# A change to a kernel

A Trainium2 kernel in Tile. Each change is traced through the code before it is run; then its result is given, and at the end why.

## The inputs

From the reference program:

~~~python
D_MODEL = 1024
BATCH = 1
SEQ = 512
DEPTH = 2
N_A_LAYERS = DEPTH // 2
N_B_LAYERS = DEPTH - N_A_LAYERS
HEAD_DIM = 64
EPS = 1e-6
ROPE_THETA = 10000.0
MLSTM_HEADS = 4
MLSTM_DV = (3 * D_MODEL // 4) // MLSTM_HEADS
MLSTM_DQK = MLSTM_DV // 2
MLSTM_QK_W = MLSTM_HEADS * MLSTM_DQK
MLSTM_V_W = MLSTM_HEADS * MLSTM_DV
MLSTM_CHUNK = 64
GATE_SOFTCAP = 15.0
M_INIT = -1e30
SWA_Q_HEADS = (3 * D_MODEL // 4) // HEAD_DIM
SWA_KV_HEADS = 4
SWA_Q_W = SWA_Q_HEADS * HEAD_DIM
SWA_KV_W = SWA_KV_HEADS * HEAD_DIM
SWA_WINDOW = 128
MEM_TOKENS = 256
MEM_HEADS = 4
MEM_HEAD_DIM = (D_MODEL // 4) // MEM_HEADS
MEM_W = MEM_HEADS * MEM_HEAD_DIM
A_IN_W = 2 * MLSTM_QK_W + 2 * MLSTM_V_W + 2 * MLSTM_HEADS + MEM_W
B_IN_W = SWA_Q_W + MEM_W
MIX_W = MLSTM_V_W + MEM_W
D_FF = ((8 * D_MODEL // 3 + 255) // 256) * 256
CHUNK = 64
Q_BLOCK = 128
N_MIXERS = 2
HEAD_DIM_2 = 128
N_MEM = 256
MEM_WIDTH = MEM_HEADS * HEAD_DIM_2
MIX_WIDTH = 2 * D_MODEL
CONV_WIDTH = MIX_WIDTH - MEM_WIDTH
def setup_inputs(seed=0):
    out = dict(first_inputs(seed))
    for name, value in second_inputs(seed + 1).items():
        if name != "x":
            out[name + "_2"] = value
    return out
def setup_inputs(seed=0):
    import zlib
    import numpy as np
    out = dict(_drawn_inputs(seed))
    spreads = {}
    factors = {'sinks_b': 6.921,
     'mem_ln_g_2': 7.032,
     'mem_ln_b_2': 8.0,
     'a_conv_b_2': 8.0,
     'a_ln_g_2': 6.067,
     'a_ln_b_2': 8.0,
     'a_post_b_2': 3.908,
     'b_w_mkv_2': 4.938,
     'b_post_b_2': 5.681}
    for name, (base, spread) in spreads.items():
        noise = np.random.default_rng([zlib.crc32(name.encode()), seed]).standard_normal(out[name].shape)
        drawn = base * np.exp(spread * noise) if base else spread * noise
        out[name] = __import__('jax').numpy.asarray(drawn.astype(out[name].dtype))
    for name, factor in factors.items():
        out[name] = (out[name] * factor).astype(out[name].dtype)
    return out
~~~

## The kernel

This version passes the check below. Parts that the changes do not touch are left out, as marked.

~~~python
import math
from contextlib import ExitStack
import numpy as np
import concourse.bass as bass
import concourse.tile as tile
from concourse import mybir
import concourse._compat as _compat
def _warn_once_fixed(msg, *args, **kwargs):
    kwargs.pop("level", None)
_compat.warn_once_per_call_stack = _warn_once_fixed
_compat.log.warn_once_per_call_stack = _warn_once_fixed
F32 = mybir.dt.float32
F32R = mybir.dt.float32r
I32 = mybir.dt.int32
U8 = mybir.dt.uint8
BF = mybir.dt.bfloat16
AF = mybir.ActivationFunctionType
OP = mybir.AluOpType
AX = mybir.AxisListType
PSUM = bass.MemoryType.PSUM
D = 1024
T = 512
NT = 4
DFF = 2816
EPS = 1e-6
LN_EPS = 1e-5
NEG = -1e30
ALPHA = 4 ** 0.25
POOL = "pool"
class Net:
    def __init__(self, es, tc, a, out, nquad=15):
        self.tc, self.nc, self.a, self.out = tc, tc.nc, a, out
        E = es.enter_context
        self.const = E(tc.tile_pool(name="const", bufs=1))
        self.quadp = E(tc.tile_pool(name="quad", bufs=nquad))
        self.st = E(tc.tile_pool(name="st", bufs=5))
        self.sm = E(tc.tile_pool(name="sm", bufs=4))
        self.mmp = E(tc.tile_pool(name="mm", bufs=4, space=PSUM))
        self.ph = None
        self.uid = 0
    def phase(self, **bufs):
        self.endphase()
        self.ph = ExitStack()
        cv = bufs.pop("cv", 0)
        self.bufs = bufs
        self.wk = self.ph.enter_context(self.tc.tile_pool(name=self.name("wk"), bufs=1, reuse_waits="tile"))
        self.cvp = None
        if cv:
            self.cvp = self.ph.enter_context(
                self.tc.tile_pool(name=self.name("cv"), bufs=cv, space=PSUM, reuse_waits="tile"))
        self.axp = self.ph.enter_context(
            self.tc.tile_pool(name=self.name("ax"), bufs=4 - cv, space=PSUM, reuse_waits="tile"))
    def endphase(self):
        if self.ph is not None:
            self.ph.close()
            self.ph = None
    def name(self, s):
        self.uid += 1
        return f"{s}_{self.uid}"
    def quad(self, dt=F32, name="q"):
        return self.quadp.tile([128, 4, 512], dt, name=self.name(name), tag="q")
    def flat(self, name="q"):
        return self.quad(name=name).rearrange("p a b -> p (a b)")
    def bank(self):
        return self.axp.tile([128, 512], F32, name=self.name("ax"), tag="ax")
    def cv(self):
        return self.cvp.tile([128, 512], F32, name=self.name("cv"), tag="cv") if self.cvp else self.bank()
    def mm(self):
        return self.mmp.tile([128, 512], F32, name=self.name("mm"), tag="mm")
    def w(self, tag, n=512, dt=F32, name=None):
        return self.wk.tile([128, n], dt, name=self.name(name or tag), tag=tag, bufs=self.bufs.get(tag, 1))
    def t4(self, name="t4"):
        return self.w("t4", 1024, name=name)
    def t2(self, name="t2"):
        return self.w("t2", 512, name=name)
    def s(self, n=1, dt=F32, tag="s"):
        return self.sm.tile([128, n], dt, name=self.name("s"), tag=f"{tag}{n}", bufs=1 if tag in ("ss", "lnst") else 4)
    def fmaj(self, nblk, name):
        n = (nblk + 3) // 4
        h = [self.quad(F32R, name + "h") for _ in range(n)]
        l = [self.quad(F32R, name + "l") for _ in range(n)]
        return [(h[k // 4][:, k % 4], l[k // 4][:, k % 4]) for k in range(nblk)], h, l
    def split(self, hi, lo, src, eng=None):
        self.nc.scalar.activation(hi, src, AF.Copy)
        (eng or self.nc.vector).tensor_sub(lo, src, hi.bitcast(F32))
    def unit(self, w, k0, nk, segs, gain=None, rows=None):
        nc = self.nc
        n = sum(l for _, l in segs)
        raw = self.st.tile([128, nk, n], F32, name=self.name("raw"), tag="raw", bufs=2)
# ... lines 90 to 99 left out
        h = self.st.tile([128, nk, n], F32R, name=self.name("wh"), tag="wh")
        lo = self.st.tile([128, nk, n], F32R, name=self.name("wl"), tag="wl")
        if gain is None:
            self.split(h, lo, raw)
        elif gain is POOL:
            nc.scalar.activation(h, raw, AF.Copy)
            nc.gpsimd.tensor_sub(lo, raw, h.bitcast(F32))
        else:
            for i in range(nk):
                g = gain[:, k0 + i:k0 + i + 1]
                nc.scalar.activation(h[:, i], raw[:, i], AF.Copy, scale=g)
                nc.vector.scalar_tensor_tensor(lo[:, i], raw[:, i], g, h[:, i].bitcast(F32),
                                               op0=OP.mult, op1=OP.subtract)
        return [(k0 + i, h[:, i], lo[:, i]) for i in range(nk)]
    def units(self, w, ks, segs, gain=None, rows=None):
        n = sum(l for _, l in segs)
        per = max(1, 1024 // n)
        per = 2 if per > 2 and n > 256 else per
        i = 0
        while i < len(ks):
            nk = 1
            while nk < per and i + nk < len(ks) and ks[i + nk] == ks[i] + nk:
                nk += 1
            yield self.unit(w, ks[i], nk, segs, gain, rows)
            i += nk
    def mm3(self, ps, ah, al, bh, bl, start, stop, **kw):
        m = self.nc.tensor.matmul
        m(ps, lhsT=ah, rhs=bh, start=start, stop=False, **kw)
        m(ps, lhsT=ah, rhs=bl, start=False, stop=False, **kw)
        m(ps, lhsT=al, rhs=bh, start=False, stop=stop, **kw)
    def proj_t(self, hT, w, segs, evac, ks=None, gain=None, rows=None, tiles=range(NT), pool=None, by_tile=False):
        n = sum(l for _, l in segs)
        ks = list(range(len(hT))) if ks is None else ks
        if by_tile:
            got = list(self.units(w, ks, segs, gain, rows))
            for t in tiles:
                ps = (pool or self.mm)()
                s = slice(t * 128, (t + 1) * 128)
                for U in got:
                    for k, wh, wl in U:
                        h, l = hT[k]
                        self.mm3(ps[:, :n], h[:, s], l[:, s], wh, wl, k == ks[0], k == ks[-1])
                evac(t, ps[:, :n])
            return
        ps = {t: (pool or self.mm)() for t in tiles}
        for U in self.units(w, ks, segs, gain, rows):
            for t in tiles:
                s = slice(t * 128, (t + 1) * 128)
                for k, wh, wl in U:
                    h, l = hT[k]
                    self.mm3(ps[t][:, :n], h[:, s], l[:, s], wh, wl, k == ks[0], k == ks[-1])
        for t in tiles:
            evac(t, ps[t][:, :n])
    def proj_f(self, hT, w, segs, blocks, evac, gain=None, ntok=T, halves=False, pool=None):
        ks = list(range(len(hT)))
        ps = [(pool or self.mm)() for _ in blocks]
        got = []
        for h0, hn in ([(0, ntok // 2), (ntok // 2, ntok // 2)] if halves else [(0, ntok)]):
            for u in (list(got) if h0 else self.units(w, ks, segs, gain)):
                if not h0:
                    got.append(u)
                for b, (c0, cn) in enumerate(blocks):
                    for k, wh, wl in u:
                        h, l = hT[k]
                        self.mm3(ps[b][:cn, h0:h0 + hn], wh[:, c0:c0 + cn], wl[:, c0:c0 + cn],
                                 h[:, h0:h0 + hn], l[:, h0:h0 + hn],
                                 k == ks[0] and h0 == 0, k == ks[-1], skip_group_check=halves)
        for b, (c0, cn) in enumerate(blocks):
            evac(b, ps[b][:cn, :ntok])
    def transpose(self, out, in_):
        n = in_.shape[0]
        return self.nc.tensor.transpose(out, in_, self.ident[:n, :n])
    def copyto(self, out, scale=None):
        return lambda b, ps: self.nc.scalar.activation(out(b), ps, AF.Copy, scale=1.0 if scale is None else scale)
    def rstd_neg(self, parts, n, div, eps=EPS):
        v = self.nc.vector
# ... lines 176 to 192 left out
    def neg(self, y):
        o = self.s(y.shape[-1])
        self.nc.vector.tensor_scalar(o, y, -1.0, None, op0=OP.mult)
        return o
    def sumsq(self, src, j=None, o=None):
        n = src.shape[-1]
        o = self.s(1) if o is None else o
        j = self.w("junk", 512, BF) if j is None else j
        self.nc.scalar.activation(j[:, :n], src, AF.Square, accum_out=o)
        return o
    def rowb(self, dst, row):
        self.nc.sync.dma_start(out=dst, in_=row.unsqueeze(0).broadcast_to([128, row.shape[0]]))
    def setup(self):
        nc, a, C = self.nc, self.a, self.const
        v = nc.vector
        self.x = [C.tile([128, 1024], F32, name=f"x{t}") for t in range(NT)]
# ... lines 209 to 211 left out
        self.ident = C.tile([128, 128], F32, name="ident")
# ... lines 213 to 215 left out
        at = 0
        for nm in ("g_mix_pre", "g_ffn_pre", "g_mem", "g_kv", "a_ln_g_2", "a_ln_b_2", "a_conv_b_2"):
            ap = a[nm]
            if len(ap.shape) == 1:
# ... lines 220 to 224 left out
        self.cols = C.tile([128, 128], F32, name="cols")
        ps = self.bank()
        self.transpose(ps[:, :at], rows[:at])
        nc.scalar.activation(self.cols[:, :at], ps[:, :at], AF.Copy)
        with self.tc.issue_after(first.ins):
            self.zero = C.tile([128, 1], F32, name="zero")
            v.memset(self.zero, 0.0)
            self.one = C.tile([128, 1], F32, name="one")
            v.memset(self.one, 1.0)
        return first
    def diff(self):
        jp = self.t2("jp").bitcast(I32)[:, :128]
        self.nc.gpsimd.iota(jp, pattern=[[1, 128]], base=0, channel_multiplier=-1)
        return jp
    def mask(self, jp, op, scale=None, dt=F32):
        m = self.w(self.name("mask"), 128, dt)
        if scale is None:
            self.nc.vector.tensor_scalar(m, jp, 0.0, None, op0=op)
        else:
            self.nc.vector.tensor_scalar(m, jp, 0.0, scale, op0=op, op1=OP.mult)
        return m
    def gcol(self, nm, l=0, per=8):
        at, nr = self.col[nm]
        return self.cols[:, at + l * per:at + (l + 1) * per]
    def rope_tables(self):
# ... lines 250 to 261 left out
        BIG = 12582912.0
# ... lines 263 to 276 left out
    def to_fmaj(self, src, dsts_h, dsts_l, t, nblk=8):
        s = slice(t * 128, (t + 1) * 128)
        for i in range(0, nblk, 4):
            n = min(4, nblk - i)
            ps = self.bank()
            for k in range(n):
                self.transpose(ps[:, k * 128:(k + 1) * 128], src[:, (i + k) * 128:(i + k + 1) * 128])
            self.split(dsts_h[i // 4][:, :n, s], dsts_l[i // 4][:, :n, s],
                       ps[:, :n * 128].rearrange("p (k n) -> p k n", k=n))
    def prenorm(self, t, hh, hl, xn=None):
        src = self.x[t]
        xn = self.t4("xn") if xn is None else xn
        ss = self.sumsq(src, xn)
        y = self.rstd_neg(ss, 1, D)
        self.nc.vector.tensor_scalar(xn, src, y, -1.0, op0=OP.mult, op1=OP.mult)
        self.to_fmaj(xn, hh, hl, t)
    def out_proj(self, mix, w, ks, tail, done, rows=None, grow=None, ln=None, gain=None, head=0):
# ... lines 294 to 304 left out
        held = {t: [] for t in range(NT)}
        def piece(t, i, c0, c1, ps, keep=None):
            x = self.x[t][:, c0:c1]
            if ln is None:
                self.sumsq(ps, o=ss[:, t, i:i + 1])
                keep = ps if keep is None else keep
                v.tensor_mul(keep, ps, gb[:, c0:c1])
                held[t].append((c0, c1, keep))
            else:
                v.scalar_tensor_tensor(x, x, ALPHA, ps, op0=OP.mult, op1=OP.add)
                v.bn_stats(ss[:, t, i * 6:i * 6 + 6], x)
        def finish(t):
# ... lines 317 to 321 left out
            else:
                mv = self.s(2)
                v.bn_aggr(mv, ss[:, t])
                v.scalar_tensor_tensor(x, x, mv[:, 0:1], lg, op0=OP.subtract, op1=OP.mult)
                yp = self.neg(self.rstd_neg(mv[:, 1:2], 1, 1, LN_EPS))
                v.scalar_tensor_tensor(x, x, yp, lb, op0=OP.mult, op1=OP.add)
            done(t)
        def run(c0, n, ks_, dst, gain=None):
            for U in self.units(w, ks_, [(c0, n)], gain, rows):
                for t in range(NT):
                    s = slice(t * 128, (t + 1) * 128)
                    for k, wh, wl in U:
                        h, l = mix[k]
                        self.mm3(dst[t], h[:, s], l[:, s], wh, wl, k == ks[0] and t in first[c0], k == ks[-1],
                                 skip_group_check=True)
        first = {0: range(NT), 512: (0, 2), D - tail: (0, 1)}
        if tail == 512:
            self.proj_t(mix, w, [(0, 512)], lambda t, ps: piece(t, 0, 0, 512, ps), ks=ks, rows=rows, gain=gain,
                        by_tile=True)
        else:
            nB = 512 - tail
            mixb = self.t4("mixb") if ln is None else None
            A = [self.mm() for _ in range(NT)]
# ... lines 345 to 347 left out
            B = [bk[t // 2][:, (t % 2) * 256:(t % 2) * 256 + nB] for t in range(NT)]
# ... lines 349 to 367 left out
        def last(t):
            if tail == 512:
                ck[t] = self.bank()
            s = slice(t * 128, (t + 1) * 128)
            for U in got:
                for k, wh, wl in U:
                    h, l = mix[k]
                    self.mm3(ck[t], h[:, s], l[:, s], wh, wl, k == ks[0] and (t < 2 or tail == 512), k == ks[-1],
                             skip_group_check=True)
        last(0)
        for t in range(NT):
# ... lines 379 to 382 left out
    def ffn(self, l, hT, done):
        nc, v, a = self.nc, self.nc.vector, self.a
        hid = [self.quad(F32R, "hid") for _ in range(11)]
        part = lambda b: hid[b // 4][:, b % 4]
        H = [(part(b), part(22 + b)) for b in range(22)]
        g = self.gcol("g_ffn_pre", l)
        w = a["w_ffn_in"][l]
        for j in range(11):
            got = {}
            def ev(b, ps):
                got[b] = ps
# ... lines 394 to 401 left out
    def mem_norm(self, src="mem", norm=None):
        nc = self.nc
        mh, ml = self.quad(F32R, "memh"), self.quad(F32R, "meml")
        mh = mh.rearrange("p a b -> p (a b)").rearrange("p (k n) -> p k n", k=8)
        ml = ml.rearrange("p a b -> p (a b)").rearrange("p (k n) -> p k n", k=8)
        for t in range(2):
            m = self.t4("mem")
            nc.sync.dma_start(out=m, in_=self.a[src][0, t * 128:(t + 1) * 128])
            if norm is None:
                ss = self.sumsq(m, self.t2("memj").bitcast(BF))
                y = self.rstd_neg(ss, 1, D)
                nc.vector.tensor_scalar(m, m, y, -1.0, op0=OP.mult, op1=OP.mult)
            else:
                norm(m)
            for i in range(0, 8, 4):
                ps = self.bank()
                for k in range(4):
                    self.transpose(ps[:, k * 128:(k + 1) * 128], m[:, (i + k) * 128:(i + k + 1) * 128])
                s = slice(t * 128, (t + 1) * 128)
                self.split(mh[:, i:i + 4, s], ml[:, i:i + 4, s], ps.rearrange("p (k n) -> p k n", k=4))
        return [(mh[:, k], ml[:, k]) for k in range(8)]
    def mem_kv(self, mT, w, gain, mk, mv, pool=None):
        mk = mk.rearrange("p (b n) -> p b n", b=2)
        mv = mv.rearrange("p (b n) -> p b n", b=2)
        self.proj_f(mT, w, [(0, 256)], [(0, 128), (128, 128)], self.copyto(lambda b: mk[:, b]), gain=gain, ntok=256,
                    pool=pool or self.bank)
        self.proj_t(mT, w, [(256, 256)], self.copyto(lambda t: mv[:, t]), gain=gain, tiles=range(2),
                    pool=pool or self.bank)
        return mk, mv
    def softmax_rows(self, ps, P, scale, nh, nk):
        nc, v = self.nc, self.nc.vector
        st = self.s(4 * nh, tag="sx").rearrange("p (i h) -> p i h", i=4)
        v.tensor_reduce(st[:, 0], ps, axis=AX.X, op=OP.max)
        v.tensor_scalar(st[:, 1], st[:, 0], -scale, None, op0=OP.mult)
        for h in range(nh):
            nc.scalar.activation(P[:, h], ps[:, h], AF.Exp, bias=st[:, 1, h:h + 1], scale=scale,
                                 accum_out=st[:, 2, h:h + 1])
        v.reciprocal(st[:, 3], st[:, 2])
        for h in range(nh):
            v.tensor_scalar(P[:, h], P[:, h], st[:, 3, h:h + 1], None, op0=OP.mult)
    def mem_attn(self, mq, mk, mv, out, wide):
        nc, v = self.nc, self.nc.vector
        sl = [slice(t * 128, (t + 1) * 128) for t in range(NT)]
        buf = {}
        def scores(t):
            q = self.flat("mP")
            P = q[:, :1024].rearrange("p (h n) -> p h n", h=4)
            buf[t] = P, q[:, 1024:].rearrange("p (c h n) -> p c h n", c=2, h=4)
            for i in range(2):
                ps = self.bank()
                for b in range(2):
                    if wide:
                        lhsT, rhs = mq[:, 2 * b + i, sl[t]], mk[:, 2 * b + i]
                    else:
                        r = slice(i * 64, (i + 1) * 64)
                        lhsT, rhs = mq[r, b, sl[t]], mk[r, b]
                    nc.tensor.matmul(ps[:, b * 256:(b + 1) * 256], lhsT=lhsT, rhs=rhs, start=True, stop=True)
                self.softmax_rows(ps.rearrange("p (h n) -> p h n", h=2), P[:, i::2], 128 ** -0.5 if wide else 0.125,
                                  2, 256)
        def values(t):
            P, pT = buf.pop(t)
            for c in range(2):
                ps = self.bank()
                for h in range(4):
                    self.transpose(ps[:, h * 128:(h + 1) * 128], P[:, h, c * 128:(c + 1) * 128])
                nc.scalar.activation(pT[:, c], ps.rearrange("p (h n) -> p h n", h=4), AF.Copy)
            ps = self.bank()
            for h in range(4):
                if wide:
                    o, vs = ps[:, h * 128:(h + 1) * 128], slice(h * 128, (h + 1) * 128)
                else:
                    i, b = h % 2, h // 2
                    o, vs = ps[i * 64:(i + 1) * 64, b * 128:(b + 1) * 128], slice(h * 64, (h + 1) * 64)
                for c in range(2):
                    nc.tensor.matmul(o, lhsT=mv[:, c, vs], rhs=pT[:, c, h], start=c == 0, stop=c == 1)
            nb = 4 if wide else 2
            out(t, ps[:, :nb * 128].rearrange("p (b n) -> p b n", b=nb))
        scores(0)
        for t in range(NT):
            if t + 1 < NT:
                scores(t + 1)
            values(t)
    def layer_a(self, hT):
        nc, v, a = self.nc, self.nc.vector, self.a
        g = self.gcol("g_mix_pre", 0)
        w = a["w_in_a"][0]
        goq = self.flat("go")
        otail = [goq[:, t * 256:(t + 1) * 256] for t in range(NT)]
        gx = self.t4("gx").rearrange("p (t c s e) -> p t c s e", t=NT, c=2, s=4)
        nc.gpsimd.memset(gx, 0.0)
        bg = self.const.tile([128, 8], F32, name="bg")
        nc.scalar.dma_start(out=bg, in_=a["b_gates_a"].broadcast_to([128, 8]))
        four = lambda ap: ap.rearrange("p (c h) -> p c h", c=2).unsqueeze(2).broadcast_to([128, 2, 4, 4])
        def ev_g(t, ps):
            v.tensor_copy(gx[:, t, :, :, :4], four(ps[:, 256:264]))
            v.tensor_add(gx[:, t, :, :, :4], gx[:, t, :, :, :4], four(bg))
            nc.scalar.activation(otail[t], ps[:, :256], AF.Tanh, scale=0.5)
        self.proj_t(hT, w, [(2048, 264)], ev_g, gain=g)
        mT = self.mem_norm()
        mk, mv = self.mem_kv(mT, a["w_mem_kv"][0], self.gcol("g_mem", 0), goq[:, 1024:1536], goq[:, 1536:])
        gr = self.quad(name="gates")
        ig, lf, m, row = (gr[:, i] for i in range(4))
        for c, dst in ((0, ig), (1, lf)):
            ps = self.bank()
            for t in range(NT):
                self.transpose(ps[:, t * 128:(t + 1) * 128], gx[:, t, c])
            nc.scalar.activation(dst, ps, AF.Tanh, scale=1.0 / 15.0)
        v.tensor_scalar(ig, ig, 15.0, None, op0=OP.mult)
        nc.scalar.activation(lf, lf, AF.Exp, scale=-15.0)
        nc.scalar.activation(lf, lf, AF.Ln, bias=1.0)
        v.tensor_scalar(lf, lf, -1.0, None, op0=OP.mult)
        v.tensor_tensor_scan(m, lf, ig, NEG, op0=OP.add, op1=OP.max)
        for S in range(1, 4):
            v.memset(lf[32 * S:32 * S + 32, :128 * S], 0.0)
        v.tensor_tensor_scan(row, lf, self.zero.to_broadcast([128, 512]), 0.0, op0=OP.add, op1=OP.add)
        v.tensor_sub(ig, ig, row)
        v.tensor_sub(row, row, m)
        cols = self.const.tile([128, 4, 4], F32, name="mcols")
        em = self.const.tile([128, 16], F32, name="em")
        for src in (ig, m):
            ps = self.bank()
            for S in range(4):
                self.transpose(ps[:, S * 128:(S + 1) * 128], src[:, S * 128:(S + 1) * 128])
            if src is ig:
                for S in range(4):
                    v.tensor_copy(cols[:, S], ps[:, S * 128 + 32 * S:S * 128 + 32 * S + 4])
            else:
                nc.scalar.activation(em.rearrange("p (t h) -> p t h", t=4),
                                     ps.rearrange("p (t n) -> p t n", t=4)[:, :, :4], AF.Exp, scale=-1.0)
        qT, kT = self.quad(name="qT"), self.quad(name="kT")
        hb = [(h * 96, 96) for h in range(4)]
        self.proj_f(hT, w, [(0, 384)], hb, self.copyto(lambda b: qT[:96, b]), gain=g)
        self.proj_f(hT, w, [(384, 384)], hb,
                    lambda b, ps: v.tensor_scalar(kT[:96, b], ps, 96 ** -0.5, None, op0=OP.mult), gain=g)
        pq = [self.flat("pt") for _ in range(3)]
        upneg = self.mask(self.diff(), OP.is_lt, NEG)
        def pt(h, S):
            if S == 0:
                return pq[0][:, h * 512:(h + 1) * 512]
            if S == 1:
                return pq[1][:, h * 512:h * 512 + 384]
            if S == 3:
                return pq[1][:, h * 512 + 384:h * 512 + 512]
            return pq[2][:, h * 256:(h + 1) * 256]
        for h in range(4):
            for S in range(4):
                n = 512 - 128 * S
                pw, W = self.bank(), pt(h, S)
                nc.tensor.matmul(pw[:, :n], lhsT=self.ident[:, 32 * S + h:32 * S + h + 1].to_broadcast([128, 128]),
                                 rhs=row[:, S * 128:], start=True, stop=False, skip_group_check=True)
                nc.tensor.matmul(pw[:, :128], lhsT=self.ident, rhs=upneg, start=False, stop=True,
                                 skip_group_check=True)
                nc.scalar.activation(W, pw[:, :n], AF.Exp, bias=cols[:, S, h:h + 1])
                pc = self.bank()
                nc.tensor.matmul(pc[:, :n], lhsT=kT[:96, h, S * 128:(S + 1) * 128], rhs=qT[:96, h, S * 128:],
                                 start=True, stop=True)
                v.tensor_mul(W, W, pc[:, :n])
        mqq = pq[2][:, 1024:].rearrange("p (b n) -> p b n", b=2)
        self.proj_f(hT, w, [(2312, 256)], [(0, 128), (128, 128)], self.copyto(lambda b: mqq[:, b]), gain=g)
        mh1, ml1 = self.quad(F32R, "mixh"), self.quad(F32R, "mixl")
        sl = [slice(t * 128, (t + 1) * 128) for t in range(NT)]
        self.mem_attn(mqq, mk, mv, lambda t, ps: self.split(mh1[:, 2:4, sl[t]], ml1[:, 2:4, sl[t]], ps), False)
        vq = [self.flat("v") for _ in range(2)]
        vx = [vq[t // 2][:, (t % 2) * 776:(t % 2 + 1) * 776].rearrange("p (h e) -> p h e", h=4) for t in range(NT)]
        for t in range(NT):
            nc.gpsimd.memset(vx[t][:, :, 192:194], 1.0)
        def ev_v0(t, ps):
            nc.scalar.activation(vx[t][:, 0:2, :192], ps[:, :384].rearrange("p (h e) -> p h e", h=2), AF.Copy)
            v.tensor_copy(vx[t][:, 2, :128], ps[:, 384:512])
        def ev_v1(t, ps):
            v.tensor_copy(vx[t][:, 2, 128:192], ps[:, :64])
            nc.scalar.activation(vx[t][:, 3, :192], ps[:, 64:256], AF.Copy)
        self.proj_t(hT, w, [(768, 512)], ev_v0, gain=g)
        self.proj_t(hT, w, [(1280, 256)], ev_v1, gain=g)
        hq = [self.flat("hn") for _ in range(2)]
        hn = [hq[t // 2][:, (t % 2) * 768:(t % 2 + 1) * 768] for t in range(NT)]
        gh = self.t4("gh")[:, :768]
        self.rowb(gh, a["g_mlstm_out"][0])
        v.tensor_scalar(gh, gh, 0.5, None, op0=OP.mult)
        for t in range(NT):
            bk = [self.bank() for _ in range(2)]
            ss, dn = self.s(4, tag="h"), self.s(4, tag="h")
            for h in range(4):
                o = bk[h // 2][:, (h % 2) * 256:(h % 2) * 256 + 194]
                for S in range(t + 1):
                    nc.tensor.matmul(o, lhsT=pt(h, S)[:, (t - S) * 128:(t - S + 1) * 128], rhs=vx[S][:, h],
                                     start=S == 0, stop=S == t)
                nc.scalar.activation(self.w("junk", 512, BF)[:, :192], o[:, :192], AF.Square, accum_out=ss[:, h:h + 1])
            for i in range(2):
                nc.scalar.activation(dn[:, 2 * i:2 * i + 2], bk[i].rearrange("p (h e) -> p h e", h=2)[:, :, 192], AF.Abs)
            v.tensor_max(dn, dn, em[:, t * 4:t * 4 + 4])
            r = self.s(4)
            v.reciprocal(r, dn)
            r2 = self.s(4)
            v.tensor_mul(r2, r, r)
# ... lines 597 to 606 left out
        def ev_o(t, ps):
            if t == 0:
                box.extend([self.quad(F32R, "mixh"), self.quad(F32R, "mixl")])
            o = self.w("ev")
            nc.scalar.activation(o, ps, AF.Tanh, scale=0.5)
            v.scalar_tensor_tensor(hn[t][:, :512], o, 1.0, hn[t][:, :512], op0=OP.add, op1=OP.mult)
            self.to_fmaj(hn[t], [box[0], mh1], [box[1], ml1], t, 6)
        self.proj_t(hT, w, [(1536, 512)], ev_o, gain=g)
        H, L = [box[0], mh1], [box[1], ml1]
        return [(H[k // 4][:, k % 4], L[k // 4][:, k % 4]) for k in range(8)]
    def rope(self, out, ps, t, nh, pair=1):
# ... lines 618 to 622 left out
        b = w.rearrange("p (j g c f) -> p g j c f", g=pair, j=n, c=2)
        tb = lambda tab: tab[:, t].unsqueeze(1).unsqueeze(1).broadcast_to([128, pair, n, 32])
        for c in range(2):
            v.tensor_mul(o[:, :, :, c], p[:, :, :, c], tb(self.ctab))
        for c in range(2):
            v.tensor_mul(b[:, :, :, c], p[:, :, :, 1 - c], tb(self.stab))
        half = lambda ap, c: ap.rearrange("p (h c f) -> p h c f", c=2, f=32)[:, :, c]
        v.tensor_sub(half(out, 0), half(out, 0), half(w, 0))
        v.tensor_add(half(out, 1), half(out, 1), half(w, 1))
    def layer_b(self, hT):
        nc, v, a = self.nc, self.nc.vector, self.a
        sl = [slice(t * 128, (t + 1) * 128) for t in range(NT)]
        kq = self.flat("kTb")
        vb = kq[:, 1024:].rearrange("p (t n) -> p t n", t=4)
        kT = kq[:, :1024].rearrange("p (b n) -> p b n", b=2)
        def ev_kv(t, ps):
            k = self.w("ev", name="k")[:, :256]
            self.rope(k, ps[:, :256], t, 4)
            nc.scalar.activation(vb[:, t], ps[:, 256:], AF.Copy)
            pb = self.bank()
            for P in range(2):
                self.transpose(pb[:, P * 128:(P + 1) * 128], k[:, P * 128:(P + 1) * 128])
            nc.scalar.activation(kT[:, :, sl[t]], pb[:, :256].rearrange("p (b n) -> p b n", b=2), AF.Copy, scale=0.125)
        self.proj_t(hT, a["w_kv"], [(0, 512)], ev_kv, gain=self.gcol("g_kv"))
        g = self.gcol("g_mix_pre", 1)
        w = a["w_in_b"][0]
        jp = self.diff()
# ... lines 650 to 652 left out
        def ev_q(P):
            def f(t, ps):
                q = self.w("ev", name="qr")[:, :384]
                self.rope(q, ps, t, 6, 2)
                pb = self.bank()
                for j in range(3):
                    self.transpose(pb[:, j * 128:(j + 1) * 128], q[:, j * 128:(j + 1) * 128])
                nc.scalar.activation(qa[P][:, :, sl[t]], pb[:, :384].rearrange("p (b n) -> p b n", b=3), AF.Copy)
            return f
        for P in range(2):
            self.proj_t(hT, w, [(P * 384, 384)], ev_q(P), gain=g)
        sink = self.const.tile([128, 12], F32, name="sink")
        nc.scalar.dma_start(out=sink, in_=a["sinks_b"].broadcast_to([128, 12]))
        mq = self.flat("mkv")
        mqq = mq[:, 1024:].rearrange("p (b n) -> p b n", b=2)
        self.proj_f(hT, w, [(768, 256)], [(0, 128), (128, 128)], self.copyto(lambda b: mqq[:, b]), gain=g)
        mT = self.mem_norm()
        mixh = [self.quad(F32R, "mixh") for _ in range(2)]
        mixl = [self.quad(F32R, "mixl") for _ in range(2)]
        SS, vd = {}, {}
        def scores(t):
            Sq = self.flat("S")
            S = SS[t] = Sq[:, :1536].rearrange("p (h n) -> p h n", h=12)
            for b in range(0, 6, 2):
                for i in range(2):
                    ps = self.bank()
                    p = ps.rearrange("p (h c n) -> p h c n", h=2, c=2)
                    r = slice(i * 64, (i + 1) * 64)
                    for e in range(2):
                        P, j = divmod(b + e, 3)
                        q, k = qa[P][r, j, sl[t]], kT[r, P]
                        if t:
                            nc.tensor.matmul(ps[:, e * 256:(e + 1) * 256], lhsT=q,
                                             rhs=k[:, (t - 1) * 128:(t + 1) * 128], start=True, stop=True)
                        else:
                            nc.tensor.matmul(p[:, e, 1], lhsT=q, rhs=k[:, sl[t]], start=True, stop=True)
                    at = [(x // 3) * 6 + i * 3 + x % 3 for x in (b, b + 1)]
                    o = S[:, at[0]:at[1] + 1:at[1] - at[0]]
                    if t:
                        nc.scalar.activation(o, p[:, :, 1], AF.Copy)
                        v.copy_predicated(o, gtmask.unsqueeze(1).broadcast_to([128, 2, 128]), p[:, :, 0])
                    else:
# ... lines 695 to 707 left out
        def values(t):
            S = SS.pop(t)
            pa = self.flat("pa")[:, :1536].rearrange("p (h n) -> p h n", h=12)
            pc = self.flat("pc")[:, :1536].rearrange("p (h n) -> p h n", h=12) if t else pa
            if t:
                vd[t] = self.t2("vd")[:, :256]
                v.tensor_sub(vd[t], vb[:, t], vb[:, t - 1])
            else:
                vd[t] = vb[:, 0]
            for c in range(3):
                ps = self.bank()
                for h in range(4):
                    self.transpose(ps[:, h * 128:(h + 1) * 128], S[:, 4 * c + h])
                p = ps.rearrange("p (h n) -> p h n", h=4)
                if t:
                    nc.scalar.activation(pa[:, 4 * c:4 * c + 4], p, AF.Copy)
                v.tensor_mul(pc[:, 4 * c:4 * c + 4], p, mup.unsqueeze(1).broadcast_to([128, 4, 128]))
            for P in range(2):
                ps = self.bank()
                for i in range(2):
                    h0 = P * 6 + i * 3
                    kv = slice((2 * P + i) * 64, (2 * P + i + 1) * 64)
                    o = ps[i * 64:(i + 1) * 64, :384]
                    nc.tensor.matmul(o, lhsT=vd[t][:, kv], rhs=pc[:, h0:h0 + 3], start=True, stop=t == 0)
                    if t:
                        nc.tensor.matmul(o, lhsT=vb[:, t - 1, kv], rhs=pa[:, h0:h0 + 3], start=False, stop=True)
                self.split(mixh[P][:, :3, sl[t]], mixl[P][:, :3, sl[t]],
                           ps[:, :384].rearrange("p (b n) -> p b n", b=3))
        ahead = 2
        for t in range(NT + ahead):
            if t < NT:
                scores(t)
            if t >= ahead:
                values(t - ahead)
        def out_m(t, ps):
            for b in range(2):
                self.split(mixh[b][:, 3, sl[t]], mixl[b][:, 3, sl[t]], ps[:, b])
        mk, mv = self.mem_kv(mT, a["w_mem_kv"][1], self.gcol("g_mem", 1), mq[:, :512], mq[:, 512:1024], self.mm)
        self.mem_attn(mqq, mk, mv, out_m, False)
        return [(mixh[k // 4][:, k % 4], mixl[k // 4][:, k % 4]) for k in (0, 1, 2, 4, 5, 6, 3, 7)]
    def mem_norm2(self):
        nc, v = self.nc, self.nc.vector
        lnq = self.flat("mln")
        self.rowb(lnq[:, :D], self.a["mem_ln_g_2"])
        self.rowb(lnq[:, D:], self.a["mem_ln_b_2"])
        def norm(m):
            st = self.s(12, tag="st")
            for i in range(2):
                v.bn_stats(st[:, i * 6:i * 6 + 6], m[:, i * 512:(i + 1) * 512])
            mv = self.s(2)
            v.bn_aggr(mv, st)
            v.scalar_tensor_tensor(m, m, mv[:, 0:1], lnq[:, :D], op0=OP.subtract, op1=OP.mult)
            yp = self.neg(self.rstd_neg(mv[:, 1:2], 1, 1, LN_EPS))
            v.scalar_tensor_tensor(m, m, yp, lnq[:, D:], op0=OP.mult, op1=OP.add)
        return self.mem_norm("mem_2", norm)
    def mem_kv2(self, mT, w):
        q = self.flat("mkv2")
        mk = q[:, :1024].rearrange("p (b n) -> p b n", b=4)
        mv = q[:, 1024:].rearrange("p (b n) -> p b n", b=2)
        for j in range(2):
            self.proj_f(mT, w, [(j * 256, 256)], [(0, 128), (128, 128)], self.copyto(lambda b: mk[:, 2 * j + b]),
                        ntok=256, pool=self.bank, gain=POOL)
        self.proj_t(mT, w, [(512, 512)], self.copyto(lambda t: mv[:, t]), tiles=range(2), pool=self.mm, gain=POOL)
        return mk, mv
    def layer_conv(self, hT):
        nc, v, a = self.nc, self.nc.vector, self.a
        w = a["a_w_in_2"][0]
        sl = [slice(t * 128, (t + 1) * 128) for t in range(NT)]
        four = [(b * 128, 128) for b in range(4)]
        hq = [self.flat("h2") for _ in range(4)]
        cw = hq[0][:, 1628:2000]
        cwr = a["a_conv_w_2"][0].rearrange("k (b p) -> (k b) p", p=128)
        for i in range(3):
            n = min(128, 372 - i * 128)
            r = self.t2("cwr")[:, :128]
            nc.scalar.dma_start(out=r[:n], in_=cwr[i * 128:i * 128 + n])
            ps = self.bank()
            self.transpose(ps[:, :n], r[:n])
            v.tensor_scalar(cw[:, i * 128:i * 128 + n], ps[:, :n], 0.5, None, op0=OP.mult)
        cb = self.gcol("a_conv_b_2", per=12)
        lg, lb = self.gcol("a_ln_g_2", per=12), self.gcol("a_ln_b_2", per=12)
        hp = [hq[b // 3][:, (b % 3) * 542:(b % 3 + 1) * 542] for b in range(12)]
        for b in range(12):
            nc.gpsimd.memset(hp[b][:, :30], 0.0)
        for j in range(6):
            if j == 3:
                mT = self.mem_norm2()
            got = {}
            def ev(b, ps):
                got[b] = ps
            self.proj_f(hT, w, [(j * 256, 256), (1536 + j * 256, 256)], four, ev, halves=j == 0, gain=POOL)
            for i in range(2):
                b = 2 * j + i
                th = self.w("ev", name="th")
                nc.scalar.activation(th, got[2 + i], AF.Tanh, scale=0.5)
                v.scalar_tensor_tensor(hp[b][:, 30:], th, 1.0, got[i], op0=OP.add, op1=OP.mult)
        S = self.t4("lnsum")
        mk, mv = self.mem_kv2(mT, a["a_w_mkv_2"][0])
        mkv_b = self.mem_kv2(mT, a["b_w_mkv_2"][0])
        qm = self.quad(name="qm")
        self.proj_f(hT, w, [(3072, 512)], four, self.copyto(lambda b: qm[:, b]), gain=POOL)
        self.mem_attn(qm, mk, mv, lambda t, ps: nc.scalar.activation(qm[:, :, sl[t]], ps, AF.Copy), True)
        gate = [self.quad(name="gate") for _ in range(3)]
        for j in range(3):
            self.proj_f(hT, w, [(3584 + j * 512, 512)], four,
                        lambda b, ps: nc.scalar.activation(gate[j][:, b], ps, AF.Silu), gain=POOL)
        y3 = self.quad(F32R, "yh"), self.quad(F32R, "yl")
        def ev_g3(b, ps):
            g = self.w("ev", name="g3")
            nc.scalar.activation(g, ps, AF.Silu)
            v.tensor_mul(g, g, qm[:, b])
            self.split(y3[0][:, b], y3[1][:, b], g)
        self.proj_f(hT, w, [(3584 + 1536, 512)], four, ev_g3, gain=POOL)
        c = lambda b, k: cw[:, k * 12 + b:k * 12 + b + 1]
        sums = {}
        for blocks in zip(range(0, 12, 2), range(1, 12, 2)):
            acc = [self.cv() for _ in blocks]
            for k in range(31):
                for b, o in zip(blocks, acc):
                    if k == 0:
                        nc.scalar.activation(o, hp[b][:, :512], AF.Identity, scale=c(b, 0), bias=cb[:, b:b + 1])
                    else:
                        v.scalar_tensor_tensor(o, hp[b][:, k:k + 512], c(b, k), o, op0=OP.mult, op1=OP.add)
            for b, o in zip(blocks, acc):
                z = hp[b][:, 30:]
                nc.scalar.activation(z, o, AF.Copy)
                sq = self.t2("sq")
                nc.scalar.activation(sq, z, AF.Square)
                sums[b] = z, sq
                if b == 0:
                    nc.gpsimd.tensor_copy(S[:, :512], z)
                    nc.gpsimd.tensor_copy(S[:, 512:], sq)
                elif b < 10:
                    nc.gpsimd.tensor_add(S[:, :512], S[:, :512], z)
                    nc.gpsimd.tensor_add(S[:, 512:], S[:, 512:], sq)
        st = self.bank()
        parts = (S[:, :512], S[:, 512:]), sums[10], sums[11]
        for t in range(NT):
            for i in range(2):
                for j, p in enumerate(parts):
                    nc.tensor.matmul(st[:, 2 * t + i:2 * t + i + 1], lhsT=p[i][:, sl[t]], rhs=self.one,
                                     start=j == 0, stop=j == 2)
        m = self.s(16, tag="lnst").rearrange("p (i t) -> p i t", i=4)
        s3 = st[:, :8].rearrange("p (t i) -> p i t", i=2)
        v.tensor_scalar(m[:, 0], s3[:, 0], 1.0 / 1536, None, op0=OP.mult)
        v.tensor_mul(m[:, 1], m[:, 0], m[:, 0])
        v.scalar_tensor_tensor(m[:, 1], s3[:, 1], 1.0 / 1536, m[:, 1], op0=OP.mult, op1=OP.subtract)
        v.tensor_scalar(m[:, 1], m[:, 1], 0.0, None, op0=OP.max)
        r = self.rstd_neg(m[:, 1], 4, 1, LN_EPS)
        v.tensor_scalar(m[:, 2], r, -1.0, None, op0=OP.mult)
        v.tensor_mul(m[:, 3], m[:, 2], m[:, 0])
        R, MR = self.bank(), self.bank()
        for t in range(NT):
            for dst, i in ((R, 2), (MR, 3)):
                self.transpose(dst[:, t * 128:(t + 1) * 128], m[:, i, t:t + 1].to_broadcast([128, 128]))
        y = []
        for q in range(3):
            h, l = self.quad(F32R, "yh"), self.quad(F32R, "yl")
            y += [(h[:, i], l[:, i]) for i in range(4)]
        for b in range(12):
            z = hp[b][:, 30:]
            v.tensor_mul(z, z, R)
            v.tensor_sub(z, z, MR)
            nc.scalar.activation(z, z, AF.Silu, scale=lg[:, b:b + 1], bias=lb[:, b:b + 1])
            v.tensor_mul(z, z, gate[b // 4][:, b % 4])
            self.split(*y[b], z, nc.gpsimd if b % 2 else None)
        return y + [(y3[0][:, i], y3[1][:, i]) for i in range(4)], mkv_b
    def layer_dsa(self, hT, mkv):
        nc, v, a = self.nc, self.nc.vector, self.a
        w = a["b_w_in_2"][0]
        sl = [slice(t * 128, (t + 1) * 128) for t in range(NT)]
        four = [(b * 128, 128) for b in range(4)]
        kv = self.quad(name="kv")
        kT, vv, ki = kv[:, 0], kv[:, 1].rearrange("p (t n) -> p t n", t=4), kv[:, 2]
        wi = kv[:, 3, :32].rearrange("p (t h) -> p t h", t=4)
        def ev_kv(t, ps):
            kt = self.w("ev", name="kt")[:, :128]
            v.tensor_copy(kt, ps[:, :128])
            nc.scalar.activation(vv[:, t], ps[:, 128:256], AF.Copy)
            v.tensor_copy(wi[:, t], ps[:, 256:264])
            pb = self.bank()
            self.transpose(pb[:, :128], kt)
            nc.scalar.activation(kT[:, sl[t]], pb[:, :128], AF.Copy, scale=128 ** -0.5)
        self.proj_t(hT, w, [(1536, 256), (2368, 8)], ev_kv)
        qi = self.quad(name="qi")
        self.proj_f(hT, w, [(2304, 64), (2304, 64)], [(0, 128)], self.copyto(lambda b: ki))
        self.proj_f(hT, w, [(1792, 512)], four, self.copyto(lambda b: qi[:, b]))
        dq = self.flat("madd")
        off = [0, 128, 384, 768]
# ... lines 897 to 903 left out
        for t in range(1, NT):
            n = 128 * (t + 1)
            acc = madd[t]
            for h in range(8):
                r0 = slice((h % 2) * 64, (h % 2) * 64 + 64)
                ps = self.bank()
                nc.tensor.matmul(ps[:, :n], lhsT=qi[r0, h // 2, sl[t]], rhs=ki[r0, :n], start=True, stop=True)
                rl = self.t2("rl")[:, :n]
                nc.scalar.activation(rl, ps[:, :n], AF.Relu)
# ... lines 913 to 918 left out
        def topk(t):
            acc = madd[t]
            for _ in range(16):
                m8 = self.s(8)
                v.max(m8, acc)
                v.match_replace(acc, m8, acc, -3e38)
            v.tensor_scalar(acc, acc, -2e38, NEG, op0=OP.is_gt, op1=OP.mult)
        q = [None] * 3
        def proj_q(g):
            q[g] = self.quad(name="qd")
            self.proj_f(hT, w, [(g * 512, 512)], four, self.copyto(lambda b: q[g][:, b]))
        slopes = [2.0 ** (-8.0 * (i + 1) / 8) for i in range(8)] + [2.0 ** (-4.0 * (2 * i + 1) / 8) for i in range(4)]
        slopes = [float(np.float32(x)) for x in slopes]
        PT = {}
        def scores(t, h):
            g, hh = divmod(h, 4)
            n = 128 * (t + 1)
            if hh % 2 == 0:
                PT[t, h // 2] = self.t4("PT").rearrange("p (c n) -> p c n", c=4)
            ps = self.bank()
            nc.tensor.matmul(ps[:, :n], lhsT=q[g][:, hh, sl[t]], rhs=kT[:, :n], start=True, stop=True)
            P = self.t2("P")[:, :n]
            v.scalar_tensor_tensor(P, dist[t], -slopes[h], madd[t], op0=OP.mult, op1=OP.add)
# ... lines 942 to 949 left out
        def values(t, h, P):
            g, hh = divmod(h, 4)
            n = 128 * (t + 1)
            pb = self.bank()
            for c in range(t + 1):
                self.transpose(pb[:, c * 128:(c + 1) * 128], P[:, c * 128:(c + 1) * 128])
            X = PT[t, h // 2]
            o = X[:, :t + 1, (hh % 2) * 128:(hh % 2) * 128 + 128]
            src = pb[:, :n].rearrange("p (c n) -> p c n", c=t + 1)
            nc.scalar.activation(o, src, AF.Copy)
            if hh % 2:
                po = self.bank()
                for c in range(t + 1):
                    nc.tensor.matmul(po[:, :256], lhsT=vv[:, c], rhs=X[:, c], start=c == 0, stop=c == t)
                nc.scalar.activation(q[g][:, hh - 1:hh + 1, sl[t]], po[:, :256].rearrange("p (h n) -> p h n", h=2), AF.Copy)
        dq2 = self.flat("dist")
        dist = [dq2[:, t * 512:t * 512 + 128 * (t + 1)] for t in range(NT)]
# ... lines 967 to 969 left out
        def attn(g):
            for t in range(NT):
                if g == 0 and t + 1 < NT:
                    topk(t + 1)
                prev = scores(t, 4 * g)
                for h in range(4 * g, 4 * g + 4):
                    nxt = scores(t, h + 1) if h < 4 * g + 3 else None
                    values(t, h, prev)
                    prev = nxt
        y = {}
        def gate(j, src):
            h, l = self.quad(F32R, "yh"), self.quad(F32R, "yl")
            def ev_g(b, ps):
                g = self.w("ev", name="g")
                nc.scalar.activation(g, ps, AF.Silu)
                v.tensor_mul(g, g, src[:, b])
                self.split(h[:, b], l[:, b], g)
            self.proj_f(hT, w, [(2888 + j * 512, 512)], four, ev_g)
            y[j] = [(h[:, b], l[:, b]) for b in range(4)]
# ... lines 989 to 994 left out
        attn(2)
        qm = self.quad(name="qm")
        self.proj_f(hT, w, [(2376, 512)], four, self.copyto(lambda b: qm[:, b]))
        gate(1, q[1])
        self.mem_attn(qm, mkv[0], mkv[1], lambda t, ps: nc.scalar.activation(qm[:, :, sl[t]], ps, AF.Copy), True)
        gate(2, q[2])
        gate(3, qm)
        return y[0] + y[1] + y[2] + y[3]
    def build(self, stop=None):
        nc, a, v = self.nc, self.a, self.nc.vector
        box = {}
        def fin():
            for t in range(NT):
                nc.sync.dma_start(out=self.out[0, t * 128:(t + 1) * 128], in_=self.x[t])
            self.endphase()
        def done_norm(t):
            if t == 0:
                box["h"] = self.fmaj(8, "hT")
            self.prenorm(t, box["h"][1], box["h"][2])
        def done_plain(t):
            if t == 0:
                box["h"] = self.fmaj(8, "hT")
            self.to_fmaj(self.x[t], box["h"][1], box["h"][2], t)
# ... lines 1018 to 1042 left out
        self.phase(**ffn)
        self.ffn(1, box["h"][0], (lambda t: None) if stop == "F1" else done_plain)
        if stop == "F1":
            return fin()
        ks = [12, 13, 14, 15] + list(range(12))
        self.phase(t4=2, t2=2, ev=2, cv=2)
        y, mkv = self.layer_conv(box["h"][0])
        self.out_proj(y, a["a_w_out_2"][0], ks, 256, (lambda t: None) if stop == "A2" else done_plain,
                      ln=(a["a_post_g_2"][0], a["a_post_b_2"][0]), gain=POOL, head=4)
        if stop == "A2":
            return fin()
        self.phase(**att)
        y = self.layer_dsa(box["h"][0], mkv)
        def store(t):
            nc.sync.dma_start(out=self.out[0, t * 128:(t + 1) * 128], in_=self.x[t])
        self.out_proj(y, a["b_w_out_2"][0], ks, 256, store, ln=(a["b_post_g_2"][0], a["b_post_b_2"][0]))
        self.endphase()
_INS = ["x", "mem", "positions", "g_mix_pre", "g_mix_post", "g_ffn_pre", "g_ffn_post", "g_mem", "w_mem_kv", "w_out",
        "w_ffn_in", "w_ffn_out", "w_in_a", "b_gates_a", "g_mlstm_out", "g_kv", "w_kv", "w_in_b", "sinks_b", "mem_2",
        "mem_ln_g_2", "mem_ln_b_2", "a_w_in_2", "a_conv_w_2", "a_conv_b_2", "a_ln_g_2", "a_ln_b_2", "a_w_mkv_2",
        "a_w_out_2", "a_post_g_2", "a_post_b_2", "b_w_in_2", "b_w_mkv_2", "b_w_out_2", "b_post_g_2", "b_post_b_2"]
def constants():
    f = np.float32
    inv = f(1.0) / (f(10000.0) ** (np.arange(0, 64, 2, dtype=f) / f(64)))
    return {"inv_freq": inv.reshape(1, 32).astype(f)}
def emit(tc, aps, out, stop=None):
    with ExitStack() as es:
        Net(es, tc, aps, out).build(stop)
def kernel(**inputs):
# ... lines 1072 to 1077 left out
    for n, arr in given.items():
        arrays[f"in_{n}_dram"] = arr
        aps[n] = nc.dram_tensor(f"in_{n}_dram", arr.shape, mybir.dt.from_np(arr.dtype), kind="ExternalInput").ap()
    out = nc.dram_tensor("out_0_dram", (1, T, D), F32, kind="ExternalOutput").ap()
# ... lines 1082 to 1086 left out
~~~

## The check

Each version is built for the chip and then run in the instruction-level simulator with its race detector on. The run must end, and the outputs must be finite and agree with the reference within bounds. A version can fail by a data race, a semaphore race, a deadlock, NaN or inf, wrong values, a read of memory that it has not written, or a refusal by the build. The simulator fills memory that was never written with NaN and refuses most reads of bytes that still belong to an earlier tile. Tile gives a tile its slot at its first write; tiles of one tag take their slots in the order in which the code first writes them, while other ready work may be reordered; a deadlock over slots is found when the kernel is built.

## Change 1, to the kernel above

~~~diff
--- before.py
+++ after.py
@@ -767,7 +767,7 @@
         for j in range(2):
             self.proj_f(mT, w, [(j * 256, 256)], [(0, 128), (128, 128)], self.copyto(lambda b: mk[:, 2 * j + b]),
                         ntok=256, pool=self.bank, gain=POOL)
-        self.proj_t(mT, w, [(512, 512)], self.copyto(lambda t: mv[:, t]), tiles=range(2), pool=self.mm, gain=POOL)
+        self.proj_t(mT, w, [(512, 512)], self.copyto(lambda t: mv[:, t]), tiles=range(2), pool=self.bank, gain=POOL)
         return mk, mv
     def layer_conv(self, hT):
         nc, v, a = self.nc, self.nc.vector, self.a
@@ -803,14 +803,14 @@
                 v.scalar_tensor_tensor(hp[b][:, 30:], th, 1.0, got[i], op0=OP.add, op1=OP.mult)
         S = self.t4("lnsum")
         mk, mv = self.mem_kv2(mT, a["a_w_mkv_2"][0])
-        mkv_b = self.mem_kv2(mT, a["b_w_mkv_2"][0])
         qm = self.quad(name="qm")
         self.proj_f(hT, w, [(3072, 512)], four, self.copyto(lambda b: qm[:, b]), gain=POOL)
-        self.mem_attn(qm, mk, mv, lambda t, ps: nc.scalar.activation(qm[:, :, sl[t]], ps, AF.Copy), True)
         gate = [self.quad(name="gate") for _ in range(3)]
         for j in range(3):
             self.proj_f(hT, w, [(3584 + j * 512, 512)], four,
                         lambda b, ps: nc.scalar.activation(gate[j][:, b], ps, AF.Silu), gain=POOL)
+        self.mem_attn(qm, mk, mv, lambda t, ps: nc.scalar.activation(qm[:, :, sl[t]], ps, AF.Copy), True)
+        mkv_b = self.mem_kv2(mT, a["b_w_mkv_2"][0])
         y3 = self.quad(F32R, "yh"), self.quad(F32R, "yl")
         def ev_g3(b, ps):
             g = self.w("ev", name="g3")
~~~

### Trace

1. The hunks in order.
- `mem_kv2`: the last `proj_t` moves from `pool=self.mm` (tag "mm", 4 banks) to `pool=self.bank` (tag "ax"). Shapes stay [128, 512] for tiles 0 and 1.
- `layer_conv`: `mkv_b = self.mem_kv2(mT, ...)` leaves its place before `qm`. This touches quad tag "q", the ax banks, and the life of `mT`.
- `layer_conv`: `self.mem_attn(qm, mk, mv, ...)` moves below the three `gate` projections, and `mkv_b` follows it. This touches the "mP" quads of tag "q", the ax banks and `qm`.

2. First hunk, banks. The phase is `self.phase(t4=2, t2=2, ev=2, cv=2)`, so `bufs=4 - cv` gives ax 2 banks, next to cv 2 and mm 4, for 8 in total. `ps = {t: (pool or self.mm)() for t in tiles}` with `tiles=range(2)` holds exactly 2 ax banks. Do two banks suffice? Both are accumulated over k = 0..7, then `evac(0)` and `evac(1)` copy them to `mv[:, 0]` and `mv[:, 1]`. The earlier `proj_f` for j=1 also holds 2, and its copies need no further bank. Each 512-column output fills one 2 KiB bank, and each bank has its own start at k=0. This use closes at `evac(t, ps[t][:, :n])`.

3. Names and data of the move. `gate` is written by Silu copies and read only in the last loop, `v.tensor_mul(z, z, gate[b // 4][:, b % 4])`. `mkv_b` is first used by the return. `mem_attn` overwrites `qm[:, :, sl[t]]` before `ev_g3` reads `qm[:, b]`. The lookahead `scores(t + 1)` reads slice t+1, while `values(t)` writes slice t. No value changes; every read still follows its writer in program order.

4. Quad slots: how many does tag "q" have, and how many are held? `nquad=15`, and `emit` passes no other number. Holders on entering the moved region:
- `hT`: `fmaj(8)` gives 2 high and 2 low quads, 4 in all. The `ev_g3` projection still reads them later.
- `hq`: 4 quads, read by the convolution. Total 8.
- `mln`: read last by `norm(m)` for t=1, then free.
- `memh`, `meml`: 2 quads. Total 10.
- `mkv2` of the first `mem_kv2`: 1, read by `mem_attn`. Total 11.
- `qm`: 1. Total 12.
- `gate`: 3, live to the final loop. Total 15.

5. The count is checked against the old order. There both `mem_kv2` calls finish before `qm`, so `memh` and `meml` are free: hT 4, hq 4, mkv2 2, qm 1 make 11. Two `mP` quads make 13. With the first mkv2 and the `mP` quads gone, 3 gates and 2 of y3 give 4+4+1+1+3+2 = 15. This agrees with the constant 15.

6. The new order at `scores(0)`. Trip i=0 takes ax bank 0, and `nc.tensor.matmul(ps[:, b * 256:...` writes it for b=0 and 1. Then `nc.scalar.activation(P[:, h], ps[:, h], AF.Exp, ...)` makes the first write of the `mP` quad, the 16th. Can any of the 15 be released before it?
- `mkv2` (first): its `mk` is read by `scores(1..3)` and its `mv` by `values`. Those `values` need P.
- `qm`: read by `scores(3)` and then by `ev_g3`.
- `hT`: held by the `ev_g3` projection, whose evacuation needs the `yh` and `yl` quads, first written after `mP`.
- `gate`: held by the final loop.
- `hq`: held by the convolution and the final loop.
- `memh`, `meml`: their last readers are the projections of the second `mem_kv2`.

7. Could those last projections be reordered ahead, since they are independent work? Their results are copied into the second `mkv2` quad, whose first write comes after `mP` in tag order. Their outputs also use tag "ax", whose two banks are first written in code order. `scores(0)` takes both banks (i=0 and i=1), and each is released only after its Exp, which waits for `mP`. The `proj_f` matmuls of the second call therefore get no bank, all reads of `mT` cannot finish, and `memh` and `meml` stay held. The cycle is `mP` slot → `memh`/`meml` release → second `mem_kv2` → ax bank or `mkv2` slot → Exp of `scores(0)` → `mP` slot.

8. Could `mP` be written before `gate[2]` to dodge the count? `gate` writes stand earlier in the code under the same tag, so all three take slots first. Even one free slot at that point would not occur, because no holder is released.

9. Remaining place: `y3` and the `y` quads come later and are not reached. The omitted parts of `build` and `out_proj` do not alter this count, as `done_plain` and `fmaj(8)` are printed.

10. Weighing: the bank change in `mem_kv2` fits, and the data order holds. Keeping `mT` alive across the three gates and `mem_attn` demands at least 16 quads out of 15, with no release possible on any schedule. The forecast is a slot deadlock found at the build.

Verdict before the run: it deadlocks (chance of passing: 4 in 100).

### Result

The version deadlocked.

~~~text
DeadlockException: Deadlock detected!
Tile wh_1646_12088 (needed by I-12090, InstActivation from kernel.py::105) is waiting for a slot of tag 'wh' of pool 'st' (bufs=5); all of that tag's slots are held by wh_1627_11942, wh_1630_11972, wh_1635_12006, wh_1638_12036, wh_1643_12070.
Tile ax_1597_11781 (needed by I-11782, InstMatmult from kernel.py::458) is waiting for a slot of tag 'ax' of pool 'ax_1355' (bufs=2); all of that tag's slots are held by ax_1592_11758, ax_1594_11769.
Tile mP_1591_11757 (needed by I-11764, InstActivation from kernel.py::437) is waiting for a slot of tag 'q' of pool 'quad' (bufs=15); all of that tag's slots are held by gate_1540_11370, gate_1541_11371, gate_1542_11372, h2_1356_10029, h2_1357_10030, h2_1358_10031, h2_1359_10032, hTh_1329_9802, hTh_1330_9803, hTl_1331_9804, hTl_1332_9805, memh_1421_10561, meml_1422_10562, mkv2_1492_11036, qm_1523_11241.
Tile raw_1651_12122 (needed by I-12123, InstDMACopy from kernel.py::93) is waiting for a slot of tag 'raw' of pool 'st' (bufs=2); all of that tag's slots are held by raw_1645_12086, raw_1648_12104.
If the tiles on a line above must be live at the same time, raise bufs= for their tag or give some of them another tag.
  line 1082, in kernel: with tile.TileContext(nc) as tc:
~~~

## Trying a fix

Step 6 found it: mP_1591 is the 16th tile of tag 'q' (bufs=15), behind memh_1421 and meml_1422; scores(0) holds both ax banks. A repair must also cover the second mP. With mT alive, 13 others may be held: one gate fits before mem_attn, not three.

~~~diff
--- before.py
+++ after.py
@@ -810,6 +810,7 @@
             self.proj_f(hT, w, [(3584 + j * 512, 512)], four,
                         lambda b, ps: nc.scalar.activation(gate[j][:, b], ps, AF.Silu), gain=POOL)
-        self.mem_attn(qm, mk, mv, lambda t, ps: nc.scalar.activation(qm[:, :, sl[t]], ps, AF.Copy), True)
-        mkv_b = self.mem_kv2(mT, a["b_w_mkv_2"][0])
+            if j == 0:
+                self.mem_attn(qm, mk, mv, lambda t, ps: nc.scalar.activation(qm[:, :, sl[t]], ps, AF.Copy), True)
+                mkv_b = self.mem_kv2(mT, a["b_w_mkv_2"][0])
         y3 = self.quad(F32R, "yh"), self.quad(F32R, "yl")
         def ev_g3(b, ps):
~~~

Before mem_attn the q holders are hT 4, h2 4, mem 2, mkv2 1, qm 1 and gate 1, or 13; two mP tiles make exactly 15. Afterwards the second mkv2 replaces the first, mT leaves, and two gates plus y3 reach 15 again. The two-bank ax use still fits, and qm is rewritten before ev_g3. The main risk is that both peaks leave no spare slot. Chance of passing: 90 in 100.

The patched version passed the check.

The run confirms that the reordered calls build and pass, though the patched version was not run on a chip. It cures the slot cycle rather than hiding it. It gives up part of the move: `gate[1]` and `gate[2]` are projected after `mem_attn` and the second `mem_kv2`, so only `gate[0]` stays ahead. No run tested the bank hunk alone.

## Why change 1 failed

The rule, from the check's description: a tile takes its slot at its first write, and tiles of one tag are first written in code order, so when a first write finds every slot held, and each holder's last reader waits for that write or for one behind it, no slot is ever freed. Before the change both `mem_kv2` calls ran before `qm`, which freed the two quads of `mT` ahead of `mP` and the gates.

On a chip. The build stops while the instructions are being ordered, so no program exists and nothing reaches a chip.

The trace in hindsight. The forecast was right. Steps 4 and 6 decided it, with 15 quads held and `mP` as the 16th; step 7 names the bank cycle.

Step 6 is false on `hT`: "held by the `ev_g3` projection, whose evacuation needs the `yh` and `yl` quads". The matmuls, not the evacuation, are the last readers of `hT`, and they use the four "mm" banks, which the second `mem_kv2` no longer takes. What stops them is their weights: that `mem_kv2` makes 2+2+4 = 8 units ahead of them, against five "wh" slots. The message shows five held and a sixth waiting. The conclusion of step 6 stands.

To carry over. When the last reader of a shared-tag tile is moved below the first writes of other tiles of that tag, recount every holder at the first write of each new tile. For each holder, ask whether its last read, with its weight slots and banks, can finish without that write.
